# A change to a kernel

A Trainium2 kernel in Tile. Each change is traced through the code before it is run; then its result is given, and at the end why.

## The reference

~~~python
import jax, jax.numpy as jnp
from jax import lax
import numpy as np
D_MODEL = 1024
BATCH = 1
SEQ = 1024
DEPTH = 2
FOX_HEADS = 8
FOX_HEAD_DIM = 64
FOX_WIDTH = FOX_HEADS * FOX_HEAD_DIM
RET_HEADS = 4
RET_HEAD_DIM = 128
RET_WIDTH = RET_HEADS * RET_HEAD_DIM
MIX_WIDTH = FOX_WIDTH + RET_WIDTH
IN_COLS = 3 * FOX_WIDTH + FOX_HEADS + 4 * RET_WIDTH
D_FF = 4 * D_MODEL
Q_BLOCK = 128
RET_CHUNK = 128
ROPE_BASE = 10000.0
LN_EPS = 1e-5
GN_EPS = 1e-5
DEEPNORM_ALPHA = (2 * DEPTH) ** 0.25
DEEPNORM_BETA = (8 * DEPTH) ** -0.25
kernel_name = "fox_retention_hybrid_deepnorm"
SPLITS = [FOX_WIDTH, 2 * FOX_WIDTH, 3 * FOX_WIDTH, 3 * FOX_WIDTH + FOX_HEADS,
          3 * FOX_WIDTH + FOX_HEADS + RET_WIDTH, 3 * FOX_WIDTH + FOX_HEADS + 2 * RET_WIDTH,
          3 * FOX_WIDTH + FOX_HEADS + 3 * RET_WIDTH]
def layernorm(x, g, b):
    xf = x.astype(jnp.float32)
    mu = jnp.mean(xf, axis=-1, keepdims=True)
    var = jnp.mean(jnp.square(xf - mu), axis=-1, keepdims=True)
    y = (xf - mu) * lax.rsqrt(var + LN_EPS)
    return (y * g + b).astype(x.dtype)
def rotary(x):
    s, d = x.shape[1], x.shape[-1]
    half = d // 2
    inv_freq = ROPE_BASE ** (-jnp.arange(half, dtype=jnp.float32) / half)
    ang = jnp.arange(s, dtype=jnp.float32)[:, None] * inv_freq[None, :]
    cos = jnp.cos(ang)[None, :, None, :]
    sin = jnp.sin(ang)[None, :, None, :]
    x1, x2 = x[..., :half].astype(jnp.float32), x[..., half:].astype(jnp.float32)
    return jnp.concatenate([x1 * cos - x2 * sin, x1 * sin + x2 * cos], axis=-1).astype(x.dtype)
def fox_attention(q, k, v, log_f):
    b, s, h, d = q.shape
    n_blocks = s // Q_BLOCK
    scale = d ** -0.5
    c = jnp.cumsum(log_f.astype(jnp.float32), axis=1).transpose(0, 2, 1)
    qb = q.reshape(b, n_blocks, Q_BLOCK, h, d).transpose(1, 0, 2, 3, 4)
    cb = c.reshape(b, h, n_blocks, Q_BLOCK).transpose(2, 0, 1, 3)
    key_pos = jnp.arange(s)
    def block(args):
        i, q_i, c_i = args
        scores = jnp.einsum('bqhd,bkhd->bhqk', q_i, k).astype(jnp.float32) * scale
        bias = c_i[..., :, None] - c[..., None, :]
        q_pos = i * Q_BLOCK + jnp.arange(Q_BLOCK)
        causal = key_pos[None, :] <= q_pos[:, None]
        logits = jnp.where(causal, scores + bias, -jnp.inf)
        p = jax.nn.softmax(logits, axis=-1)
        return jnp.einsum('bhqk,bkhd->bqhd', p.astype(v.dtype), v)
    out = lax.map(block, (jnp.arange(n_blocks), qb, cb))
    return out.transpose(1, 0, 2, 3, 4).reshape(b, s, h * d)
def retention_chunkwise(q, k, v, gamma):
    b, s, h, dk = q.shape
    dv = v.shape[-1]
    n_chunks = s // RET_CHUNK
    log_g = jnp.log(gamma)
    idx = jnp.arange(RET_CHUNK, dtype=jnp.float32)
    diff = idx[:, None] - idx[None, :]
    decay_mask = jnp.where(diff >= 0,
                           jnp.exp(log_g[:, None, None] * jnp.maximum(diff, 0.0)), 0.0)
    xi = jnp.exp(log_g[:, None] * (idx + 1.0))[..., None]
    zeta = jnp.exp(log_g[:, None] * (RET_CHUNK - 1.0 - idx))[..., None]
    chunk_decay = jnp.exp(log_g * RET_CHUNK)[:, None, None]
    def to_chunks(t):
        return t.reshape(b, n_chunks, RET_CHUNK, h, t.shape[-1]).transpose(1, 0, 3, 2, 4)
    def step(state, inp):
        q_i, k_i, v_i = inp
        inner = jnp.einsum('bhqd,bhkd->bhqk', q_i, k_i) * decay_mask
        o = (jnp.einsum('bhqk,bhkv->bhqv', inner, v_i)
             + jnp.einsum('bhqd,bhdv->bhqv', q_i * xi, state))
        state = chunk_decay * state + jnp.einsum('bhkd,bhkv->bhdv', k_i * zeta, v_i)
        return state, o
    state0 = jnp.zeros((b, h, dk, dv), jnp.float32)
    _, out = lax.scan(step, state0, (to_chunks(q), to_chunks(k), to_chunks(v)))
    return out.transpose(1, 0, 3, 2, 4).reshape(b, s, h, dv)
def head_groupnorm(x, g):
    xf = x.astype(jnp.float32)
    mu = jnp.mean(xf, axis=-1, keepdims=True)
    var = jnp.mean(jnp.square(xf - mu), axis=-1, keepdims=True)
    return ((xf - mu) * lax.rsqrt(var + GN_EPS) * g).astype(x.dtype)
def hybrid_layer(x, w_in, w_out, w_ff1, w_ff2, ln1_g, ln1_b, ln2_g, ln2_b, b_forget, ret_gn_g, gamma):
    b, s, _ = x.shape
    proj = jnp.einsum('bsd,dc->bsc', x, w_in)
    fq, fk, fv, f_logit, rq, rk, rv, rg = jnp.split(proj, SPLITS, axis=-1)
    fshape = (b, s, FOX_HEADS, FOX_HEAD_DIM)
    log_f = jax.nn.log_sigmoid((f_logit + b_forget).astype(jnp.float32))
    fox_out = fox_attention(fq.reshape(fshape), fk.reshape(fshape), fv.reshape(fshape), log_f)
    rshape = (b, s, RET_HEADS, RET_HEAD_DIM)
    q_r = rotary(rq.reshape(rshape))
    k_r = rotary(rk.reshape(rshape)) * (RET_HEAD_DIM ** -0.5)
    ret = retention_chunkwise(q_r, k_r, rv.reshape(rshape), gamma)
    ret = head_groupnorm(ret, ret_gn_g).reshape(b, s, RET_WIDTH).astype(x.dtype)
    ret_out = jax.nn.silu(rg) * ret
    mixed = jnp.concatenate([fox_out.astype(x.dtype), ret_out], axis=-1)
    mix = jnp.einsum('bsc,cd->bsd', mixed, w_out)
    x = layernorm(DEEPNORM_ALPHA * x + mix, ln1_g, ln1_b)
    hid = jnp.square(jax.nn.relu(jnp.einsum('bsd,df->bsf', x, w_ff1)))
    ff = jnp.einsum('bsf,fd->bsd', hid, w_ff2)
    return layernorm(DEEPNORM_ALPHA * x + ff, ln2_g, ln2_b)
def setup_inputs(seed: int = 0) -> dict:
    key = jax.random.key(seed)
    ks = jax.random.split(key, 12)
    f32 = jnp.float32
    x = jax.random.normal(ks[0], (BATCH, SEQ, D_MODEL), f32)
    w_in = jax.random.normal(ks[1], (DEPTH, D_MODEL, IN_COLS), f32) * D_MODEL ** -0.5
    col = jnp.arange(IN_COLS)
    is_value = (((col >= SPLITS[1]) & (col < SPLITS[2]))
                | ((col >= SPLITS[5]) & (col < SPLITS[6])))
    w_in = w_in * jnp.where(is_value, DEEPNORM_BETA, 1.0).astype(f32)
    w_out = jax.random.normal(ks[2], (DEPTH, MIX_WIDTH, D_MODEL), f32) * (MIX_WIDTH ** -0.5 * DEEPNORM_BETA)
    w_ff1 = jax.random.normal(ks[3], (DEPTH, D_MODEL, D_FF), f32) * (D_MODEL ** -0.5 * DEEPNORM_BETA)
    w_ff2 = jax.random.normal(ks[4], (DEPTH, D_FF, D_MODEL), f32) * (D_FF ** -0.5 * DEEPNORM_BETA)
    ln1_g = 1.0 + 0.02 * jax.random.normal(ks[5], (DEPTH, D_MODEL), f32)
    ln1_b = 0.02 * jax.random.normal(ks[6], (DEPTH, D_MODEL), f32)
    ln2_g = 1.0 + 0.02 * jax.random.normal(ks[7], (DEPTH, D_MODEL), f32)
    ln2_b = 0.02 * jax.random.normal(ks[8], (DEPTH, D_MODEL), f32)
    b_forget = jax.random.uniform(ks[9], (DEPTH, FOX_HEADS), f32, 1.0, 5.0)
    ret_gn_g = 1.0 + 0.02 * jax.random.normal(ks[10], (DEPTH, RET_HEADS, RET_HEAD_DIM), f32)
    return {"x": x, "w_in": w_in, "w_out": w_out, "w_ff1": w_ff1, "w_ff2": w_ff2,
            "ln1_g": ln1_g, "ln1_b": ln1_b, "ln2_g": ln2_g, "ln2_b": ln2_b,
            "b_forget": b_forget, "ret_gn_g": ret_gn_g}
def reference(x, w_in, w_out, w_ff1, w_ff2, ln1_g, ln1_b, ln2_g, ln2_b, b_forget, ret_gn_g):
    gamma = 1.0 - jnp.exp2(-5.0 - jnp.arange(RET_HEADS, dtype=jnp.float32))
    for layer in range(DEPTH):
        x = hybrid_layer(x, w_in[layer], w_out[layer], w_ff1[layer], w_ff2[layer],
                         ln1_g[layer], ln1_b[layer], ln2_g[layer], ln2_b[layer],
                         b_forget[layer], ret_gn_g[layer], gamma)
    return x
_drawn_inputs = setup_inputs
def setup_inputs(seed=0):
    import zlib
    import numpy as np
    out = dict(_drawn_inputs(seed))
    spreads = {}
    factors = {'ret_gn_g': 8.0}
    for name, (base, spread) in spreads.items():
        noise = np.random.default_rng([zlib.crc32(name.encode()), seed]).standard_normal(out[name].shape)
        drawn = base * np.exp(spread * noise) if base else spread * noise
        out[name] = __import__('jax').numpy.asarray(drawn.astype(out[name].dtype))
    for name, factor in factors.items():
        out[name] = (out[name] * factor).astype(out[name].dtype)
    return out
~~~

## The kernel

This version passes the check below. Parts that the changes do not touch are left out, as marked.

~~~python
from contextlib import ExitStack
import numpy as np
import concourse.bass as bass
import concourse.tile as tile
from concourse import mybir
from concourse._compat import with_exitstack
F32 = mybir.dt.float32
F32R = mybir.dt.float32r
BF16 = mybir.dt.bfloat16
AF = mybir.ActivationFunctionType
ALU = mybir.AluOpType
PSUM = bass.MemoryType.PSUM
DRAM = bass.MemoryType.DRAM
P = 128
S = 1024
D = 1024
L = 2
FH, FD = 8, 64
RH, RD = 4, 128
NT = S // P
C_FQ, C_FK, C_FV = 0, 512, 1024
C_RQ, C_RK, C_RV, C_RG = 1544, 2056, 2568, 3080
ALPHA = (2 * L) ** 0.25
EPS = 1e-5
# ... lines 25 to 34 stand in the diff
    ang = np.arange(S, dtype=np.float32)[:, None] * inv.astype(np.float32)[None, :]
    rope = np.stack([np.cos(ang), np.sin(ang)], axis=1).astype(np.float32)
    eye = np.eye(P, dtype=np.float32)
    j, i = np.meshgrid(np.arange(P), np.arange(P), indexing="ij")
    keep = (j <= i).astype(np.float32)
# ... lines 40 to 49 left out
def hybrid_trunk(ctx: ExitStack, tc, x, w_in, w_out, w_ff1, w_ff2, ln1_g, ln1_b, ln2_g, ln2_b,
                 b_forget, ret_gn_g, cst_d, rope_d, out):
    nc = tc.nc
    A, V, G, PE, SP = nc.scalar, nc.vector, nc.gpsimd, nc.tensor, nc.sync
    cp = ctx.enter_context(tc.tile_pool(name="cp", bufs=1))
    act = ctx.enter_context(tc.tile_pool(name="act", bufs=ACT_SLOTS))
    wp = ctx.enter_context(tc.tile_pool(name="wp", bufs=RING))
    dp = ctx.enter_context(tc.tile_pool(name="dp", bufs=1, space=DRAM))
    ps_mm = ctx.enter_context(tc.tile_pool(name="psmm", bufs=2, space=PSUM))
    ps_qk = ctx.enter_context(tc.tile_pool(name="psqk", bufs=2, space=PSUM))
    ps_tr = ctx.enter_context(tc.tile_pool(name="pstr", bufs=2, space=PSUM))
    ps_pv = ctx.enter_context(tc.tile_pool(name="pspv", bufs=2, space=PSUM))
    cst = cp.tile([P, 576], F32, tag="cst", name="cst")
    SP.dma_start(cst, cst_d)
    ident = cst[:, 0:128]
    keep2 = cst[:, 128:384]
    gq = cst[:, 512:544]
    gk = cst[:, 544:576]
    ibf = cp.tile([P, P], BF16, tag="ibf", name="ibf")
    V.tensor_copy(ibf, ident)
    mbf = cp.tile([P, P], BF16, tag="mbf", name="mbf")
# ... lines 71 to 77 stand in the diff
    v_d = dp.tile([S, FH, 2, FD], F32R, tag="v_d", name="v_d")
    c_d = dp.tile([FH, S], F32, tag="c_d", name="c_d")
    r_d = dp.tile([S, RH * RD], F32, tag="r_d", name="r_d")
    x_d = dp.tile([S, D], F32, tag="x_d", name="x_d")
    uid = [0]
    def nm(s):
        uid[0] += 1
        return f"{s}_{uid[0]}"
    rot = [0]
    def bank():
        rot[0] += 1
# ... lines 89 to 94 stand in the diff
            V.tensor_tensor(lo, src, hi.bitcast(F32), op=ALU.subtract)
        else:
            A.mul(hi, src, scale)
            V.scalar_tensor_tensor(lo, src, scale, hi.bitcast(F32), op0=ALU.mult, op1=ALU.subtract)
    specs, order = {}, []
    def spec(key, ap):
        specs[key] = ap
        order.append(key)
    for l in range(L):
        wi = w_in[l].rearrange("(k p) c -> p k c", p=P)
        wo = w_out[l].rearrange("(k p) c -> p k c", p=P)
        w1 = w_ff1[l].rearrange("(k p) c -> p k c", p=P)
# ... lines 107 to 111 left out
        for r in range(2):
            for name, c0 in (("rq", C_RQ), ("rk", C_RK), ("rg", C_RG), ("rv", C_RV)):
                block((name, r), c0 + 256 * r, 256)
        for p in range(FH // 2):
            for name, c0 in (("fq", C_FQ), ("fk", C_FK)):
                spec((l, name, p), wi[:, :, c0 + 128 * p : c0 + 128 * p + 128])
# ... lines 118 to 130 stand in the diff
        key = order[emitted[0]]
        emitted[0] += 1
        src = specs[key]
        _, kk, cc = src.shape
        st = wp.tile([P, kk, cc], F32, tag="wst", name=nm("wst"), bufs=2)
        SP.dma_start(st, src)
        hi = wp.tile([P, kk, cc], F32R, tag="whi", name=nm("whi"))
        lo = wp.tile([P, kk, cc], F32R, tag="wlo", name=nm("wlo"))
        split(hi, lo, st)
        loaded[key] = (hi, lo)
    def weight(*key):
        while emitted[0] < min(len(order), place[key] + 1 + AHEAD):
            load_next()
        return loaded.pop(key)
    def mm3(ps, lhs, rhs, ks, first=True, last=True):
        n = len(ks)
        for i, k in enumerate(ks):
            for j, (a, b) in enumerate(((1, 0), (0, 1), (0, 0))):
                PE.matmul(ps, lhs(a, k), rhs(b, k), start=first and i == 0 and j == 0,
                          stop=last and i == n - 1 and j == 2)
# ... lines 151 to 154 left out
        def tile(self, part, g, h):
            key = (part, g, h)
            if key not in self.t:
                self.t[key] = self.pool.tile([P, 4, 512], F32R, tag=self.tag, name=nm(self.tag))
            return self.t[key]
        def at(self, part, k, t0, n):
            t = self.t[(part, k // 4, t0 // 512)]
            return t[:, k % 4, t0 % 512 : t0 % 512 + n]
    def transpose_in(dst, src, tt, groups=2):
        for g in range(groups):
            tr = ps_tr.tile([P, 4, P], F32, tag="tr", name=nm("tr"))
            for j in range(4):
                PE.transpose(tr[:, j, :], src[:, (4 * g + j) * P : (4 * g + j + 1) * P], ident)
            o = (tt % 4) * P
            split(dst.tile(0, g, tt // 4)[:, :, o : o + P], dst.tile(1, g, tt // 4)[:, :, o : o + P], tr)
    def rstd_of(pool, mv, n):
        sd = pool.tile([P, n], F32, tag="sd", name=nm("sd"), bufs=2)
        G.tensor_scalar(sd, mv[:, :, 1], EPS, 1.0, op0=ALU.add, op1=ALU.mult)
        rs = pool.tile([P, n], F32, tag="rs", name=nm("rs"), bufs=2)
        G.tensor_tensor(rs, sd, half[:, 0:n], op=ALU.pow)
# ... lines 175 to 205 stand in the diff
        z = pool.tile([P, NT, FH], F32, tag="z", name=nm("z"), bufs=1)
        for tt in range(NT):
            ps = bank()
            mm3(ps[:, 0:264], lambda a, k: xT.at(a, k, tt * P, P), lambda b, k: wv[k // 4][b][:, k % 4, :], range(8))
            store(ps[:, 0:256], tt, 1, 4)
            V.tensor_tensor(z[:, tt, :], ps[:, 256:264], bf, op=ALU.add)
        return z
    def forget_sums(z, pool):
# ... lines 214 to 217 left out
        na, e, u, d, ru, ln, sp = (t(s) for s in ("f_na", "f_e", "f_u", "f_d", "f_ru", "f_ln", "f_sp"))
        V.scalar_tensor_tensor(na, zf, -1.0, zf, op0=ALU.mult, op1=ALU.min)
        A.activation(e, na, AF.Exp)
        V.tensor_scalar(u, e, 1.0, None, op0=ALU.add)
        V.scalar_tensor_tensor(d, u, -1.0, e, op0=ALU.add, op1=ALU.subtract)
        V.reciprocal(ru, u)
        A.activation(ln, u, AF.Ln)
        V.tensor_tensor(d, d, ru, op=ALU.mult)
# ... lines 226 to 239 stand in the diff
            for tp in range(NT // 2):
                ps = bank()
                for j in range(2):
# ... lines 243 to 250 stand in the diff
                rb = pool.tile([P, 2, 2, 2, 64], F32, tag="rb", name=nm("rb"), bufs=2)
                for j in range(2):
                    tt = 2 * tp + j
                    for h in range(2):
                        sc = gt[:, tt * RH + 2 * r + h : tt * RH + 2 * r + h + 1]
                        for o, tab in ((ra, cos), (rb, sin)):
                            V.scalar_tensor_tensor(o[:, j, h], p4[:, j, h], sc,
                                                   tab[:, tt, :].unsqueeze(1).broadcast_to([P, 2, 64]),
                                                   op0=ALU.mult, op1=ALU.mult)
                nat = pool.tile([P, 2, 2, 2, 64], F32, tag="n" + name, name=nm("n" + name), bufs=4 if natural is not None else 2)
                for j in range(2):
                    G.tensor_tensor(nat[:, j, :, 0, :], ra[:, j, :, 0, :], rb[:, j, :, 1, :], op=ALU.subtract)
# ... lines 263 to 275 stand in the diff
        kT = rotate("rk", gk, kn)
        gates = []
        for tp, ps in project("rg"):
            gt = pool.tile([P, 2, 256], F32, tag="gt", name=nm("gt"), bufs=4)
            A.activation(gt.rearrange("p a b -> p (a b)"), ps, AF.Silu)
# ... lines 281 to 327 stand in the diff
                ps = ps_mm.tile([P, 512], F32, tag="mm", name=nm("mm"))
# ... lines 329 to 339 stand in the diff
            t = pool.tile([P, RH * RD], F32, tag="rl", name=nm("rl"), bufs=1)
# ... lines 341 to 350 stand in the diff
            for part in range(2):
                kt = pool.tile([P, S], F32R, tag=f"ks{part}", name=nm("ks"), bufs=2)
# ... lines 353 to 421 stand in the diff
            cos = pool.tile([P, NT, 64], F32, tag="cos", name=nm("cos"))
# ... lines 423 to 467 stand in the diff
            if c < 4:
                return mix[c][:, part, t0 : t0 + n]
            return mr.at(part, c - 4, t0, n)
        with tc.tile_pool(name=f"p3_{l}", bufs=1) as pool:
            acc = []
            for tp in range(NT // 2):
                if tp == 0:
                    a = pool.tile([P, 2, D], F32, tag="acc", name=nm("acc"))
# ... lines 476 to 480 left out
            lg = pool.tile([P, D], F32, tag="lg", name=nm("lg"))
            lb = pool.tile([P, D], F32, tag="lb", name=nm("lb"))
# ... lines 483 to 488 left out
                        x1T.t[(part, g, hf)] = pool.tile([P, 4, 512], F32R, tag="x1T", name=nm("x1T"), bufs=8)
            stats = pool.tile([P, NT, 2, 6], F32, tag="stats", name=nm("stats"))
            for dq in range(4):
                w = {g: weight(l, "wo", dq, g) for g in (1, 0)}
                for tp in range(NT // 2):
# ... lines 494 to 497 left out
                    zz = acc[tp][:, :, 256 * dq : 256 * dq + 256]
                    V.scalar_tensor_tensor(zz, zz, ALPHA, ps.rearrange("p (j n) -> p j n", j=2), op0=ALU.mult, op1=ALU.add)
                    if dq % 2 == 1:
                        for j in range(2):
                            V.bn_stats(stats[:, 2 * tp + j, dq // 2, :], acc[tp][:, j, 512 * (dq // 2) : 512 * (dq // 2) + 512])
# ... lines 503 to 555 stand in the diff
        layer(l, xT, nxt)
        xT = nxt
_INS = ['x', 'w_in', 'w_out', 'w_ff1', 'w_ff2', 'ln1_g', 'ln1_b', 'ln2_g', 'ln2_b', 'b_forget', 'ret_gn_g']
def kernel(**inputs):
# ... lines 560 to 563 left out
    def put(name, a):
        arrays[name] = a
        args.append(nc.dram_tensor(name, a.shape, mybir.dt.from_np(a.dtype), kind="ExternalInput").ap())
# ... lines 567 to 572 left out
    args.append(nc.dram_tensor("out_0_dram", (S, D), F32, kind="ExternalOutput").ap())
# ... lines 574 to 577 left out
~~~

## The check

Each version is built for the chip and then run in the instruction-level simulator with its race detector on. The run must end, and the outputs must be finite and agree with the reference within bounds. A version can fail by a data race, a semaphore race, a deadlock, NaN or inf, wrong values, a read of memory that it has not written, or a refusal by the build. The simulator fills memory that was never written with NaN and refuses most reads of bytes that still belong to an earlier tile. Tile gives a tile its slot at its first write; tiles of one tag take their slots in the order in which the code first writes them, while other ready work may be reordered; a deadlock over slots is found when the kernel is built.

## Change 1, to the kernel above

~~~diff
--- before.py
+++ after.py
@@ -25,10 +25,20 @@
 NEG = -1.0e30
 BIG = 3.0e38
 NM = 32
-CH = 2
+CHUNKS = [[2 * c, 2 * c + 1] for c in range(14)] + [[28, 29, 30, 31]]
+CUT1 = 0
+CUT2 = 0
+CUT_FROM = 5
+LN_LAG = 1
+TR_LAG = 2
 ACT_SLOTS = 11
 RING = 4
 AHEAD = 2
+SC_BUFS = 4
+PT_BUFS = 3
+DEPTH = 1
+LAG = 2
+FILL = (16, 16, 16, 16, 16, 16, 8, 8)
 def _consts():
     half = RD // 2
     inv = np.float32(10000.0) ** (-np.arange(half, dtype=np.float32) / np.float32(half))
@@ -71,7 +81,7 @@
     V.tensor_copy(mbf, cst[:, 384:512])
     half = cp.tile([P, 2], F32, tag="half", name="half")
     V.memset(half, -0.5)
-    ones = cp.tile([FH, S], F32, tag="ones", name="ones")
+    ones = cp.tile([FH, 512], F32, tag="ones", name="ones")
     V.memset(ones, 1.0)
     q_d = dp.tile([FH, 2, FD, S], F32R, tag="q_d", name="q_d")
     k_d = dp.tile([FH, 2, FD, S], F32R, tag="k_d", name="k_d")
@@ -89,6 +99,22 @@
         if rot[0] % 2:
             return ps_mm.tile([P, 512], F32, tag="mm", name=nm("mm"))
         return ps_qk.tile([P, 512], F32, tag="qk", name=nm("qk"))
+    waiting = []
+    def defer(n, fn):
+        waiting.append([n, fn])
+    def tick():
+        now = []
+        for it in waiting:
+            it[0] -= 1
+            if it[0] <= 0:
+                now.append(it)
+        for it in now:
+            waiting.remove(it)
+        for it in now:
+            it[1]()
+    def settle():
+        while waiting:
+            tick()
     def split(hi, lo, src, scale=1.0):
         if scale == 1.0:
             A.copy(hi, src)
@@ -118,13 +144,12 @@
         for dq in range(4):
             for g in (1, 0):
                 spec((l, "wo", dq, g), wo[:, 4 * g : 4 * g + 4, 256 * dq : 256 * dq + 256])
-        for c in range(NM // CH + 1):
-            if c < NM // CH:
-                for m in range(CH * c, CH * c + CH):
+        for i, c in enumerate(CHUNKS):
+            for cc in CHUNKS[0:2] if i == 0 else CHUNKS[i + 1 : i + 2]:
+                for m in cc:
                     spec((l, "w1", m), w1[:, :, P * m : P * m + P])
-            if c > 0:
-                for m in range(CH * (c - 1), CH * c):
-                    spec((l, "w2", m), w_ff2[l][P * m : P * m + P, :].unsqueeze(1))
+            for m in c:
+                spec((l, "w2", m), w_ff2[l][P * m : P * m + P, :].unsqueeze(1))
     place = {k: n for n, k in enumerate(order)}
     loaded, emitted = {}, [0]
     def load_next():
@@ -175,31 +200,35 @@
         nb = pool.tile([P, n], F32, tag="nb", name=nm("nb"), bufs=2)
         V.scalar_tensor_tensor(nb, mv[:, :, 0], -1.0, rs, op0=ALU.mult, op1=ALU.mult)
         return rs, nb
-    def layernorm(pool, z, st, g, b):
+    def layernorm(pool, z, st, g, b, cut=0):
         mv = pool.tile([P, 1, 2], F32, tag="mv", name=nm("mv"), bufs=2)
         V.bn_aggr(mv[:, 0, :], st)
         rs, nb = rstd_of(pool, mv, 1)
         A.activation(z, z, AF.Identity, bias=nb, scale=rs)
         V.tensor_tensor(z, z, g, op=ALU.mult)
-        V.tensor_tensor(z[:, 0:512], z[:, 0:512], b[:, 0:512], op=ALU.add)
-        G.tensor_tensor(z[:, 512:1024], z[:, 512:1024], b[:, 512:1024], op=ALU.add)
+        if cut:
+            V.tensor_tensor(z[:, 0:cut], z[:, 0:cut], b[:, 0:cut], op=ALU.add)
+        G.tensor_tensor(z[:, cut:D], z[:, cut:D], b[:, cut:D], op=ALU.add)
     def rows(ap, n):
         return ap.partition_broadcast(n)
-    def project_values(l, xT, pool):
+    def project_values(l, xT, pool, prepare):
         wv = [weight(l, "va", g) for g in range(2)]
         def store(ps, t0, nt, h0):
             vt = pool.tile([P, nt, 4, 2, FD], F32R, tag="vt", name=nm("vt"), bufs=2)
-            src = ps.rearrange("p (t h d) -> p t h d", t=nt, h=4)
-            split(vt[:, :, :, 0, :], vt[:, :, :, 1, :], src)
+            src = ps.rearrange("p (a b d) -> p a b d", b=2, d=FD)
+            v4 = vt.rearrange("p t (a b) s d -> p (t a) (b s) d", b=2)
+            split(v4[:, :, 0:4:3, :], v4[:, :, 1:3, :], src)
             dst = v_d[t0 * P : (t0 + nt) * P, h0 : h0 + 4, :, :]
             SP.dma_start(dst.rearrange("(t p) h s d -> p t (h s d)", p=P).bitcast(F32),
                          vt.rearrange("p t h s d -> p t (h s d)").bitcast(F32))
         for tp in range(NT // 2):
+            prepare(tp + 1)
             ps = bank()
             for j in range(2):
                 mm3(ps[:, 256 * j : 256 * j + 256], lambda a, k: xT.at(a, k, (2 * tp + j) * P, P),
                     lambda b, k: wv[k // 4][b][:, k % 4, :], range(8))
             store(ps, 2 * tp, 2, 0)
+            tick()
         wv = [weight(l, "vb", g) for g in range(2)]
         bf = pool.tile([P, FH], F32, tag="bf", name=nm("bf"), bufs=1)
         SP.dma_start(bf, rows(b_forget[l], P))
@@ -226,14 +255,16 @@
         V.tensor_tensor(ln, ln, d, op=ALU.subtract)
         V.scalar_tensor_tensor(sp, zf, 0.0, ln, op0=ALU.min, op1=ALU.subtract)
         sums = pool.tile([FH, S], F32, tag="f_c", name=nm("f_c"), bufs=1)
-        for g in range(2):
-            tr = ps_tr.tile([FH, 512], F32, tag="tr", name=nm("tr"))
-            for j in range(4):
-                tt = 4 * g + j
-                PE.transpose(tr[:, j * P : (j + 1) * P], sp[:, tt * FH : (tt + 1) * FH], ident)
-            V.tensor_tensor_scan(sums[:, 512 * g : 512 * g + 512], ones[:, 0:512], tr,
-                                 0.0 if g == 0 else sums[:, 511:512], op0=ALU.mult, op1=ALU.subtract)
-        SP.dma_start(c_d, sums)
+        def finish():
+            for g in range(2):
+                tr = ps_tr.tile([FH, 512], F32, tag="tr", name=nm("tr"))
+                for j in range(4):
+                    tt = 4 * g + j
+                    PE.transpose(tr[:, j * P : (j + 1) * P], sp[:, tt * FH : (tt + 1) * FH], ident)
+                V.tensor_tensor_scan(sums[:, 512 * g : 512 * g + 512], ones, tr,
+                                     0.0 if g == 0 else sums[:, 511:512], op0=ALU.mult, op1=ALU.subtract)
+            SP.dma_start(c_d, sums)
+        defer(2, finish)
     def retention(l, r, xT, pool, cos, sin, gn):
         def project(name):
             w = [weight(l, (name, r), g) for g in range(2)]
@@ -243,8 +274,17 @@
                     mm3(ps[:, 256 * j : 256 * j + 256], lambda a, k: xT.at(a, k, (2 * tp + j) * P, P),
                         lambda b, k: w[k // 4][b][:, k % 4, :], range(8))
                 yield tp, ps
+                tick()
         def rotate(name, gt, natural):
             trans = []
+            def turn(nat):
+                tr = ps_tr.tile([P, 2, 2, P], F32, tag="tr", name=nm("tr"))
+                for h in range(2):
+                    for j in range(2):
+                        PE.transpose(tr[:, h, j, :], nat[:, j, h].rearrange("p a d -> p (a d)"), ident)
+                tq = pool.tile([P, 2, 2, P], F32, tag="t" + name, name=nm("t" + name), bufs=4)
+                A.copy(tq, tr)
+                trans.append(tq)
             for tp, ps in project(name):
                 p4 = ps.rearrange("p (t h a d) -> p t h a d", t=2, h=2, a=2)
                 ra = pool.tile([P, 2, 2, 2, 64], F32, tag="ra", name=nm("ra"), bufs=2)
@@ -263,13 +303,7 @@
                     G.tensor_tensor(nat[:, j, :, 1, :], ra[:, j, :, 1, :], rb[:, j, :, 0, :], op=ALU.add)
                 if natural is not None:
                     natural.append(nat)
-                tr = ps_tr.tile([P, 2, 2, P], F32, tag="tr", name=nm("tr"))
-                for h in range(2):
-                    for j in range(2):
-                        PE.transpose(tr[:, h, j, :], nat[:, j, h].rearrange("p a d -> p (a d)"), ident)
-                tq = pool.tile([P, 2, 2, P], F32, tag="t" + name, name=nm("t" + name), bufs=4)
-                A.copy(tq, tr)
-                trans.append(tq)
+                defer(2, lambda nat=nat: turn(nat))
             return trans
         qT = rotate("rq", gq, None)
         kn = []
@@ -281,47 +315,53 @@
             for j in range(2):
                 G.tensor_tensor(gt[:, j, :], gt[:, j, :], gn[:, 256 * r : 256 * r + 256], op=ALU.mult)
             gates.append(gt)
-        state = None
+        states = {}
+        def scores(tp, j, vt):
+            tt = 2 * tp + j
+            pa = ps_tr.tile([P, 512], F32, tag="tr", name=nm("tr"))
+            for h in range(2):
+                PE.matmul(pa[:, h * P : h * P + P], kT[tp][:, h, j, :], qT[tp][:, h, j, :], start=True, stop=True)
+            if tt < NT - 1:
+                for h in range(2):
+                    PE.matmul(pa[:, 256 + h * P : 256 + h * P + P], kn[tp][:, j, h].rearrange("p a d -> p (a d)"),
+                              vt[:, j, h, :], start=True, stop=True)
+            inner = pool.tile([P, 256], F32, tag="inner", name=nm("inner"), bufs=2)
+            V.tensor_tensor(inner, pa[:, 0:256], keep2, op=ALU.mult)
+            if tt < NT - 1:
+                states[tt + 1] = pool.tile([P, 256], F32, tag="state", name=nm("state"), bufs=3)
+                if tt == 0:
+                    V.tensor_copy(states[1], pa[:, 256:512])
+                else:
+                    V.tensor_tensor(states[tt + 1], states[tt], pa[:, 256:512], op=ALU.add)
+            return inner
+        def outputs(tp, j, vt, inner):
+            tt = 2 * tp + j
+            po = ps_pv.tile([P, 512], F32, tag="pv", name=nm("pv"))
+            for h in range(2):
+                hs = slice(h * P, h * P + P)
+                PE.matmul(po[:, hs], inner[:, hs], vt[:, j, h, :], start=True, stop=tt == 0)
+                if tt > 0:
+                    PE.matmul(po[:, hs], qT[tp][:, h, j, :], states[tt][:, hs], start=False, stop=True)
+            st = pool.tile([P, 2, 6], F32, tag="rst", name=nm("rst"), bufs=2)
+            mv = pool.tile([P, 2, 2], F32, tag="rmv", name=nm("rmv"), bufs=2)
+            for h in range(2):
+                V.bn_stats(st[:, h, :], po[:, h * P : h * P + P])
+                V.bn_aggr(mv[:, h, :], st[:, h, :])
+            rs, nb = rstd_of(pool, mv, 2)
+            on = pool.tile([P, 256], F32, tag="on", name=nm("on"), bufs=2)
+            for h in range(2):
+                hs = slice(h * P, h * P + P)
+                A.activation(on[:, hs], po[:, hs], AF.Identity, bias=nb[:, h : h + 1], scale=rs[:, h : h + 1])
+            G.tensor_tensor(on, on, gates[tp][:, j, :], op=ALU.mult)
+            SP.dma_start(r_d[tt * P : tt * P + P, 256 * r : 256 * r + 256], on)
+        def core(tp, vt):
+            inner = [scores(tp, j, vt) for j in range(2)]
+            defer(1, lambda: [outputs(tp, j, vt, inner[j]) for j in range(2)])
         for tp, ps in project("rv"):
-            vt = pool.tile([P, 2, 2, P], F32, tag="rvt", name=nm("rvt"), bufs=2)
+            vt = pool.tile([P, 2, 2, P], F32, tag="rvt", name=nm("rvt"), bufs=3)
             A.copy(vt.rearrange("p a b c -> p (a b c)"), ps)
-            for j in range(2):
-                tt = 2 * tp + j
-                pa = ps_tr.tile([P, 512], F32, tag="tr", name=nm("tr"))
-                for h in range(2):
-                    PE.matmul(pa[:, h * P : h * P + P], kT[tp][:, h, j, :], qT[tp][:, h, j, :], start=True, stop=True)
-                if tt < NT - 1:
-                    for h in range(2):
-                        PE.matmul(pa[:, 256 + h * P : 256 + h * P + P], kn[tp][:, j, h].rearrange("p a d -> p (a d)"),
-                                  vt[:, j, h, :], start=True, stop=True)
-                inner = pool.tile([P, 256], F32, tag="inner", name=nm("inner"), bufs=2)
-                V.tensor_tensor(inner, pa[:, 0:256], keep2, op=ALU.mult)
-                old = state
-                if tt < NT - 1:
-                    state = pool.tile([P, 256], F32, tag="state", name=nm("state"), bufs=2)
-                    if old is None:
-                        V.tensor_copy(state, pa[:, 256:512])
-                    else:
-                        V.tensor_tensor(state, old, pa[:, 256:512], op=ALU.add)
-                po = ps_pv.tile([P, 512], F32, tag="pv", name=nm("pv"))
-                for h in range(2):
-                    hs = slice(h * P, h * P + P)
-                    PE.matmul(po[:, hs], inner[:, hs], vt[:, j, h, :], start=True, stop=old is None)
-                    if old is not None:
-                        PE.matmul(po[:, hs], qT[tp][:, h, j, :], old[:, hs], start=False, stop=True)
-                st = pool.tile([P, 2, 6], F32, tag="rst", name=nm("rst"), bufs=2)
-                mv = pool.tile([P, 2, 2], F32, tag="rmv", name=nm("rmv"), bufs=2)
-                for h in range(2):
-                    V.bn_stats(st[:, h, :], po[:, h * P : h * P + P])
-                    V.bn_aggr(mv[:, h, :], st[:, h, :])
-                rs, nb = rstd_of(pool, mv, 2)
-                on = pool.tile([P, 256], F32, tag="on", name=nm("on"), bufs=2)
-                for h in range(2):
-                    hs = slice(h * P, h * P + P)
-                    A.activation(on[:, hs], po[:, hs], AF.Identity, bias=nb[:, h : h + 1], scale=rs[:, h : h + 1])
-                G.tensor_tensor(on, on, gates[tp][:, j, :], op=ALU.mult)
-                SP.dma_start(r_d[tt * P : tt * P + P, 256 * r : 256 * r + 256], on)
-    def project_qk(l, p, xT, pool):
+            defer(2, lambda tp=tp, vt=vt: core(tp, vt))
+    def project_qk(l, p, xT):
         for name, dst, scale in (("fq", q_d, FD**-0.5), ("fk", k_d, 1.0)):
             w = weight(l, name, p)
             for hf in range(2):
@@ -329,11 +369,12 @@
                 for k in range(8):
                     mm3(ps, lambda a, k: w[a][:, k, :], lambda b, k: xT.at(b, k, 512 * hf, 512), [k], k == 0, k == 7)
                     yield
-                ev = pool.tile([P, 2, 512], F32R, tag="ev", name=nm("ev"), bufs=1)
+                ev = wp.tile([P, 2, 512], F32R, tag="ev", name=nm("ev"), bufs=1)
                 split(ev[:, 0, :], ev[:, 1, :], ps, scale)
                 for a in range(2):
                     SP.dma_start(dst[2 * p + a, :, :, 512 * hf : 512 * hf + 512].rearrange("s d n -> d s n").bitcast(F32),
                                  ev[64 * a : 64 * a + 64].bitcast(F32))
+                tick()
                 yield
     def ret_transposes(mr, pool):
         for tt in range(NT):
@@ -341,10 +382,9 @@
             SP.dma_start(t, r_d[tt * P : tt * P + P, :])
             transpose_in(mr, t, tt, groups=1)
             yield
-    def attention(p, pool, vpad, mix, fill):
-        pv = [ps_pv.tile([P, 512], F32, tag="pv", name=nm("pv")) for _ in range(2)]
-        for e in range(2):
-            h = 2 * p + e
+    def attention(pool, mixes, fill):
+        pv, heads, pvq = {}, {}, []
+        def load(h):
             qs = pool.tile([P, S], F32R, tag="qs", name=nm("qs"), bufs=2)
             SP.dma_start(qs.bitcast(F32), q_d[h].rearrange("s d n -> (s d) n").bitcast(F32))
             ks = []
@@ -353,69 +393,104 @@
                 for a in range(2):
                     SP.dma_start(kt[64 * a : 64 * a + 64].bitcast(F32), k_d[h, part].bitcast(F32))
                 ks.append(kt)
-            vp = vpad[e]
-            for a in range(2):
-                SP.dma_start(vp[:, :, a, 64 * e : 64 * e + 64].bitcast(F32),
-                             v_d[:, h, a, :].rearrange("(t p) d -> p t d", p=P).bitcast(F32))
+            vp = pool.tile([P, NT, P], F32R, tag="vp", name=nm("vp"), bufs=2)
+            SP.dma_start(vp.bitcast(F32), v_d[:, h].rearrange("(t p) s d -> p t (s d)", p=P).bitcast(F32))
             ncb = pool.tile([P, S], F32, tag="ncb", name=nm("ncb"), bufs=1)
             SP.dma_start(ncb, rows(c_d[h], P))
             ref = pool.tile([P, 4], F32, tag="ref", name=nm("ref"), bufs=2)
             G.tensor_scalar(ref, ncb.rearrange("p (a b) -> p a b", b=256)[:, :, 0], -1.0, 1.0, op0=ALU.mult, op1=ALU.mult)
-            for qq in range(4):
-                n = 256 * (qq + 1)
-                rel = pool.tile([P, S], F32, tag="rel", name=nm("rel"), bufs=2)
-                G.tensor_scalar(rel[:, 0:n], ncb[:, 0:n], ref[:, qq : qq + 1], 1.0, op0=ALU.add, op1=ALU.mult)
-                probs = []
-                for rb in (2 * qq, 2 * qq + 1):
-                    ne = (rb + 1) * P
-                    sc = pool.tile([P, S], F32, tag="sc", name=nm("sc"), bufs=3)
-                    mx = None
-                    for c0 in range(0, n, 512):
-                        w = min(512, n - c0)
-                        we = min(w, ne - c0)
-                        ps = ps_qk.tile([P, 512], F32, tag="qk", name=nm("qk"))
-                        last = c0 + w == n
-                        for part in range(2):
-                            PE.matmul(ps[:, 0:w], qs[:, rb * P : rb * P + P], ks[part][:, c0 : c0 + w],
-                                      start=part == 0, stop=part == 1 and not last)
-                        if last:
-                            o = rb * P - c0
-                            PE.matmul(ps[:, o : o + P], ibf, mbf, start=False, stop=True)
-                        m2 = pool.tile([P, 1], F32, tag="mx", name=nm("mx"), bufs=6)
-                        V.tensor_tensor_reduce(out=sc[:, c0 : c0 + we], in0=ps[:, 0:we], in1=rel[:, c0 : c0 + we], scale=-1.0,
-                                               scalar=BIG if mx is None else mx, op0=ALU.add, op1=ALU.min, accum_out=m2)
-                        mx = m2
-                    sm = pool.tile([P, 1], F32, tag="sm", name=nm("sm"), bufs=4)
-                    A.activation(sc[:, 0:ne], sc[:, 0:ne], AF.Exp, bias=mx, scale=-1.0, accum_out=sm)
-                    ri = pool.tile([P, 1], F32, tag="ri", name=nm("ri"), bufs=4)
-                    V.reciprocal(ri, sm)
-                    G.tensor_scalar(sc[:, 0:ne], sc[:, 0:ne], ri, 1.0, op0=ALU.mult, op1=ALU.mult)
-                    probs.append(sc)
-                for jp in range(qq + 1):
-                    diag = jp == qq
-                    tr = ps_tr.tile([P, 4, P], F32, tag="tr", name=nm("tr"))
-                    js = (2 * jp + 1, 2 * jp) if diag else (2 * jp, 2 * jp + 1)
-                    for i, j in enumerate(js):
-                        for rb in range(2):
-                            if diag and i == 0 and rb == 0:
-                                continue
-                            PE.transpose(tr[:, 2 * i + rb, :], probs[rb][:, j * P : j * P + P], ident)
-                    pt = [pool.tile([P, 4, P], F32R, tag=f"pt{a}", name=nm("pt"), bufs=3) for a in range(2)]
-                    f = 1 if diag else 0
-                    if diag:
-                        for a in range(2):
-                            G.memset(pt[a][:, 0, :].bitcast(F32), 0.0)
-                    split(pt[0][:, f:4, :], pt[1][:, f:4, :], tr[:, f:4, :])
-                    o = pv[qq // 2][:, (qq % 2) * 256 : (qq % 2) * 256 + 256]
-                    for i, j in enumerate(js):
-                        for s, (a, b) in enumerate(((1, 0), (0, 1), (0, 0))):
-                            PE.matmul(o, vp[:, j, a, :], pt[b][:, 2 * i : 2 * i + 2, :],
-                                      start=e == 0 and qq % 2 == 0 and jp == 0 and i == 0 and s == 0,
-                                      stop=e == 1 and qq % 2 == 1 and diag and i == 1 and s == 2)
-                if e == 1 and qq % 2 == 1:
-                    hs = slice(512 * (qq // 2), 512 * (qq // 2) + 512)
-                    split(mix[:, 0, hs], mix[:, 1, hs], pv[qq // 2])
-                fill(qq + 1)
+            heads[h] = (qs, ks, ncb, ref, vp)
+        def front(h, qq):
+            if h not in heads:
+                load(h)
+            qs, ks, ncb, ref, _ = heads[h]
+            n = 256 * (qq + 1)
+            rel = pool.tile([P, S], F32, tag="rel", name=nm("rel"), bufs=2)
+            G.tensor_scalar(rel[:, 0:n], ncb[:, 0:n], ref[:, qq : qq + 1], 1.0, op0=ALU.add, op1=ALU.mult)
+            probs = []
+            for rb in (2 * qq, 2 * qq + 1):
+                ne = (rb + 1) * P
+                sc = pool.tile([P, S], F32, tag="sc", name=nm("sc"), bufs=SC_BUFS)
+                mx = None
+                for c0 in range(0, n, 512):
+                    w = min(512, n - c0)
+                    we = min(w, ne - c0)
+                    ps = ps_qk.tile([P, 512], F32, tag="qk", name=nm("qk"))
+                    last = c0 + w == n
+                    for part in range(2):
+                        PE.matmul(ps[:, 0:w], qs[:, rb * P : rb * P + P], ks[part][:, c0 : c0 + w],
+                                  start=part == 0, stop=part == 1 and not last)
+                    if last:
+                        o = rb * P - c0
+                        PE.matmul(ps[:, o : o + P], ibf, mbf, start=False, stop=True)
+                    m2 = pool.tile([P, 1], F32, tag="mx", name=nm("mx"), bufs=6)
+                    V.tensor_tensor_reduce(out=sc[:, c0 : c0 + we], in0=ps[:, 0:we], in1=rel[:, c0 : c0 + we], scale=-1.0,
+                                           scalar=BIG if mx is None else mx, op0=ALU.add, op1=ALU.min, accum_out=m2)
+                    mx = m2
+                sm = pool.tile([P, 1], F32, tag="sm", name=nm("sm"), bufs=4)
+                A.activation(sc[:, 0:ne], sc[:, 0:ne], AF.Exp, bias=mx, scale=-1.0, accum_out=sm)
+                ri = pool.tile([P, 1], F32, tag="ri", name=nm("ri"), bufs=4)
+                V.reciprocal(ri, sm)
+                G.tensor_scalar(sc[:, 0:ne], sc[:, 0:ne], ri, 1.0, op0=ALU.mult, op1=ALU.mult)
+                probs.append(sc)
+            return probs
+        def back(h, qq, probs):
+            for jp in range(qq + 1):
+                diag = jp == qq
+                tr = ps_tr.tile([P, 4, P], F32, tag="tr", name=nm("tr"))
+                js = (2 * jp + 1, 2 * jp) if diag else (2 * jp, 2 * jp + 1)
+                for i, j in enumerate(js):
+                    for rb in range(2):
+                        if diag and i == 0 and rb == 0:
+                            continue
+                        PE.transpose(tr[:, 2 * i + rb, :], probs[rb][:, j * P : j * P + P], ident)
+                pt = [pool.tile([P, 4, P], F32R, tag=f"pt{a}", name=nm("pt"), bufs=PT_BUFS) for a in range(2)]
+                f = 1 if diag else 0
+                if diag:
+                    for a in range(2):
+                        G.memset(pt[a][:, 0, :].bitcast(F32), 0.0)
+                split(pt[0][:, f:4, :], pt[1][:, f:4, :], tr[:, f:4, :])
+                pvq.append((h, qq, jp, js, pt))
+                if len(pvq) > LAG:
+                    values(*pvq.pop(0))
+        def values(h, qq, jp, js, pt):
+            p, e = h // 2, h % 2
+            diag = jp == qq
+            hq = qq // 2
+            if (h, hq) not in pv:
+                pv[(h, hq)] = ps_pv.tile([P, 512], F32, tag="pv", name=nm("pv"))
+            ob = pv[(h, hq)]
+            vp = heads[h][4]
+            for i, j in enumerate(js):
+                for b in range(2):
+                    PE.matmul(ob[:, (qq % 2) * 256 : (qq % 2) * 256 + 256], vp[:, j, :], pt[b][:, 2 * i : 2 * i + 2, :],
+                              start=qq % 2 == 0 and jp == 0 and i == 0 and b == 0,
+                              stop=qq % 2 == 1 and diag and i == 1 and b == 1)
+            if qq % 2 == 1 and diag:
+                if p not in mixes:
+                    mixes[p] = act.tile([P, 2, S], F32R, tag="act", name=nm("mix"))
+                m = mixes[p]
+                own = slice(64 * e, 64 * e + 64)
+                oth = slice(64 - 64 * e, 128 - 64 * e)
+                hs = slice(512 * hq, 512 * hq + 512)
+                ot = pool.tile([P, 512], F32, tag="ot", name=nm("ot"), bufs=2)
+                A.copy(ot, ob)
+                ox = pool.tile([P, 512], F32, tag="ox", name=nm("ox"), bufs=2)
+                SP.dma_start(ox[own], ot[oth])
+                V.tensor_tensor(ot[own], ot[own], ox[own], op=ALU.add)
+                split(m[own, 0, hs], m[own, 1, hs], ot[own])
+        steps = [(h, qq) for h in range(FH) for qq in range(4)]
+        pend = []
+        for st in steps:
+            pend.append((st, front(*st)))
+            if len(pend) > DEPTH:
+                (h, qq), probs = pend.pop(0)
+                back(h, qq, probs)
+            fill(*st)
+        for (h, qq), probs in pend:
+            back(h, qq, probs)
+        while pvq:
+            values(*pvq.pop(0))
     def layer(l, xT, nxt):
         src = x if l == 0 else x_d
         with tc.tile_pool(name=f"p1_{l}", bufs=1) as pool:
@@ -423,45 +498,48 @@
             sin = pool.tile([P, NT, 64], F32, tag="sin", name=nm("sin"))
             rp = rope_d.rearrange("(t p) s d -> p t s d", p=P)
             gn = pool.tile([P, RH * RD], F32, tag="gn", name=nm("gn"))
+            staged = {}
+            def fetch(tp):
+                xs = act.tile([P, 2, D], F32, tag="act", name=nm("xs"))
+                for j in range(2):
+                    SP.dma_start(xs[:, j, :], x[(2 * tp + j) * P : (2 * tp + j + 1) * P, :])
+                staged[tp] = xs
+            def prepare(tp):
+                if l == 0 and tp < NT // 2:
+                    for j in range(2):
+                        transpose_in(xT, staged[tp][:, j, :], 2 * tp + j)
             if l == 0:
-                for tp in range(NT // 2):
-                    xs = act.tile([P, 2, D], F32, tag="act", name=nm("xs"))
-                    for j in range(2):
-                        SP.dma_start(xs[:, j, :], x[(2 * tp + j) * P : (2 * tp + j + 1) * P, :])
-                    for j in range(2):
-                        transpose_in(xT, xs[:, j, :], 2 * tp + j)
+                fetch(0)
+                load_next()
+                load_next()
+                for tp in range(1, NT // 2):
+                    fetch(tp)
+                prepare(0)
             SP.dma_start(cos, rp[:, :, 0, :])
             SP.dma_start(sin, rp[:, :, 1, :])
             SP.dma_start(gn, rows(ret_gn_g[l].rearrange("h d -> (h d)"), P))
-            z = project_values(l, xT, pool)
+            z = project_values(l, xT, pool, prepare)
             forget_sums(z, pool)
             for r in range(2):
                 retention(l, r, xT, pool, cos, sin, gn)
-        mix = []
+            for _ in project_qk(l, 0, xT):
+                pass
+            settle()
+        mix = {}
         mr = Tokens(act, "act")
         with tc.tile_pool(name=f"p2_{l}", bufs=1) as pool:
-            vpad = []
-            for e in range(2):
-                vp = pool.tile([P, NT, 2, P], F32R, tag=f"vp{e}", name=nm("vp"))
-                V.memset(vp[:, :, :, 64 * (1 - e) : 64 * (1 - e) + 64].bitcast(F32), 0.0)
-                vpad.append(vp)
-            for _ in project_qk(l, 0, xT, pool):
-                pass
             def rest():
                 for p in range(1, FH // 2):
-                    yield from project_qk(l, p, xT, pool)
+                    yield from project_qk(l, p, xT)
                 yield from ret_transposes(mr, pool)
             work = rest()
-            def fill(n):
-                for _ in range(2 * n):
+            done = [0, 0.0]
+            def fill(h, qq):
+                done[1] += FILL[h] * (qq + 1) / 10
+                while done[0] < done[1]:
+                    done[0] += 1
                     next(work, None)
-            for p in range(FH // 2):
-                m = act.tile([P, 2, S], F32R, tag="act", name=nm("mix"))
-                attention(p, pool, vpad, m, fill)
-                mix.append(m)
-                if p == FH // 2 - 2:
-                    for _ in range(36 * (p + 1)):
-                        pass
+            attention(pool, mix, fill)
             for _ in work:
                 pass
         def mixed(part, c, t0, n):
@@ -503,53 +581,70 @@
                     if dq == 3:
                         for j in range(2):
                             tt = 2 * tp + j
-                            layernorm(pool, acc[tp][:, j, :], stats[:, tt], lg, lb)
-                            transpose_in(x1T, acc[tp][:, j, :], tt)
+                            zt = acc[tp][:, j, :]
+                            defer(LN_LAG, lambda zt=zt, tt=tt: (
+                                layernorm(pool, zt, stats[:, tt], lg, lb, CUT1),
+                                defer(TR_LAG, lambda: transpose_in(x1T, zt, tt))))
+                        tick()
             lg2 = pool.tile([P, D], F32, tag="lg", name=nm("lg"))
             lb2 = pool.tile([P, D], F32, tag="lb", name=nm("lb"))
             SP.dma_start(lg2, rows(ln2_g[l], P))
             SP.dma_start(lb2, rows(ln2_b[l], P))
             stats2 = pool.tile([P, NT, 2, 6], F32, tag="stats2", name=nm("stats2"))
-            def ff1(m):
-                w = weight(l, "w1", m)
-                hid = act.tile([P, 2, S], F32R, tag="act", name=nm("hid"))
-                for hf in range(2):
-                    hs = slice(512 * hf, 512 * hf + 512)
-                    ps = bank()
-                    mm3(ps, lambda a, k: w[a][:, k, :], lambda b, k: x1T.at(b, k, 512 * hf, 512), range(8))
-                    r = pool.tile([P, 512], F32, tag="relu", name=nm("relu"), bufs=1)
-                    A.activation(r, ps, AF.Relu)
-                    A.activation(hid[:, 0, hs], r, AF.Square)
-                    G.tensor_tensor(r, r, r, op=ALU.mult)
-                    V.tensor_tensor(hid[:, 1, hs], r, hid[:, 0, hs].bitcast(F32), op=ALU.subtract)
-                return hid
-            def ff2(c, hids):
-                w = [weight(l, "w2", CH * c + i) for i in range(CH)]
+            ws, hid = {}, {}
+            def ff1(m, hf):
+                if hf == 0:
+                    ws[m] = weight(l, "w1", m)
+                    hid[m] = act.tile([P, 2, S], F32R, tag="act", name=nm("hid"))
+                w = ws[m]
+                hs = slice(512 * hf, 512 * hf + 512)
+                ps = bank()
+                mm3(ps, lambda a, k: w[a][:, k, :], lambda b, k: x1T.at(b, k, 512 * hf, 512), range(8))
+                r = pool.tile([P, 512], F32, tag="relu", name=nm("relu"), bufs=1)
+                A.activation(r, ps, AF.Relu)
+                A.activation(hid[m][:, 0, hs], r, AF.Square)
+                G.tensor_tensor(r, r, r, op=ALU.mult)
+                V.tensor_tensor(hid[m][:, 1, hs], r, hid[m][:, 0, hs].bitcast(F32), op=ALU.subtract)
+                tick()
+            def ff2(ms):
+                w = {m: weight(l, "w2", m) for m in ms}
+                final = ms[-1] == NM - 1
                 for tt in range(NT):
                     z = acc[tt // 2][:, tt % 2, :]
                     for dh in range(2):
                         ds_ = slice(512 * dh, 512 * dh + 512)
                         ps = bank()
-                        mm3(ps, lambda a, f: hids[f][:, a, tt * P : tt * P + P], lambda b, f: w[f][b][:, 0, ds_], range(CH))
-                        if c == 0:
+                        mm3(ps, lambda a, f: hid[f][:, a, tt * P : tt * P + P], lambda b, f: w[f][b][:, 0, ds_], ms)
+                        if ms[0] == 0:
                             V.scalar_tensor_tensor(z[:, ds_], z[:, ds_], ALPHA, ps, op0=ALU.mult, op1=ALU.add)
                         else:
                             V.tensor_tensor(z[:, ds_], z[:, ds_], ps, op=ALU.add)
-                        if c == NM // CH - 1:
+                        if final:
                             V.bn_stats(stats2[:, tt, dh, :], z[:, ds_])
-                    if c == NM // CH - 1:
-                        layernorm(pool, z, stats2[:, tt], lg2, lb2)
-                        if nxt is None:
-                            SP.dma_start(out[tt * P : tt * P + P, :], z)
-                        else:
-                            SP.dma_start(x_d[tt * P : tt * P + P, :], z)
-                            transpose_in(nxt, z, tt)
-            prev = None
-            for c in range(NM // CH + 1):
-                cur = [ff1(m) for m in range(CH * c, CH * c + CH)] if c < NM // CH else None
-                if prev is not None:
-                    ff2(c - 1, prev)
-                prev = cur
+                    if final:
+                        def end(z=z, tt=tt):
+                            layernorm(pool, z, stats2[:, tt], lg2, lb2, CUT2 if tt < CUT_FROM or nxt is not None else 512)
+                            if nxt is None:
+                                SP.dma_start(out[tt * P : tt * P + P, :], z)
+                            else:
+                                SP.dma_start(x_d[tt * P : tt * P + P, :], z)
+                                defer(TR_LAG, lambda: transpose_in(nxt, z, tt))
+                        defer(LN_LAG, end)
+                        tick()
+                if final and nxt is None:
+                    settle()
+            for hf in range(2):
+                for c in CHUNKS[0:2]:
+                    for m in c:
+                        ff1(m, hf)
+                if hf == 0:
+                    settle()
+            for i, c in enumerate(CHUNKS):
+                if i > 0 and i + 1 < len(CHUNKS):
+                    for m in CHUNKS[i + 1]:
+                        for hf in range(2):
+                            ff1(m, hf)
+                ff2(c)
     xT = Tokens(act, "act")
     for l in range(L):
         nxt = Tokens(act, "act") if l + 1 < L else None
~~~

### Trace

1. Hunks in order.
- Constants: `CHUNKS`, cuts, lags, `SC_BUFS = 4`, `LAG = 2`, `FILL`. `ones` shrinks to 512 columns.
- `defer`/`tick`/`settle` add a delay queue. The weight order follows `CHUNKS` (tags wst, whi, wlo).
- `layernorm` gets `cut`. `project_values` calls `prepare`, and `store` writes vt as hi,lo / lo,hi by head parity.
- `forget_sums`, `turn`, `core`, `outputs` are deferred. state and rvt have 3 slots.
- `ev` moves from the phase pool to `wp`.
- Attention splits into load/front/back/values. It has one `vp` per head, one pv bank per (head, half), new `ot`/`ox`, and `mixes` in act.
- `layer`: xs is staged, `project_qk(l, 0, xT)` moves to phase 1, and `fill(h, qq)` is paced by `FILL`.
- Feed-forward: deferred norms and transposes, `ff1(m, hf)`, and a last chunk of four.

2. Delay queue. Does a callback run twice or get lost? Items leave `waiting` before they run, and items added meanwhile start counting at the next tick. Phase 1 ends with `settle()` inside its pool. Closed.

3. Weight ring, RING 4. `ff1` holds w1 0 to 3 across both halves. `weight(l, "w1", 2)` and `weight(l, "w1", 3)` also emit w2 0 and 1, whose whi writes wait for w1 0. That slot is freed by the matmuls of `ff1(0, 1)`, which need only x1T, w1 0 (already loaded) and a bank. No cycle. The last chunk takes four w2 tiles, all of the ring and no more.

4. Act slots at the start, 11 of 8192 bytes. Four xs plus four xT halves make 8. `prepare(2)` adds four, but xs 0 and 1 are already consumed. Fits.

5. Retention. `core(tp)` runs at the tick of tp+1. At the next tick `core(tp+1)` precedes `outputs(tp)` in the code, with inner at bufs=2. Does the third inner write lock? It waits for the matmul of `outputs(tp, 0)`, which needs inner 0, an older state and a pv bank, none behind the blocked write. The fourth state, with 3 slots, waits for `outputs(0, 1)` in the same way. Other ready work may proceed, so this closes. vt lives for three trips and has 3 slots. nat of "rq" lives for two and has 2.

6. Value layout. `v4[:, :, 0:4:3, :]` takes slots 0 and 3: the hi of an even head at s=0, the hi of an odd head at s=1. lo fills slots 1 and 2. Then `vp[:, j, :]` as lhsT puts the hi product in partitions 64e to 64e+63 and the lo product in the other half. `SP.dma_start(ox[own], ot[oth])` moves the other half, and the add takes both inputs at one start partition, so they share a quadrant. Both pt parts are multiplied. Values are right.

7. PSUM flags. Each (head, half) owns a bank. `start` holds at the even qq, first product only; the odd qq uses the other columns, whose bits are clear, so it overwrites first. The Trainium skill's PSUM page allows one clearing matmul followed by groups on disjoint columns. Closed.

8. SBUF in phase 2. cp is 2304 + 256 + 256 + 32 + 2048 = 4896. act is 90112. wp is wst 2·4224 + whi 4·4224 + wlo 4·4224 + ev 4096 = 46336. The pool holds qs 8192, ks 16384, vp 8192, ncb 4096, rel 8192, sc 16384, pt 12288, ot 4096, ox 4096, rl 2048 = 83968. The sum is 225312, plus small tiles. The same sum before the change is 6944 + 90112 + 42240 + 83968 = 223264, already above 208 KiB, so the build of the passing code does not stop at that figure. Growth is 2048, and the total is below 224 KiB (229376). Phase 3 has lines left out, so its total cannot be formed with certainty.

9. Fill pacing. Who writes q_d and k_d of a head before `load(h)` reads them? `project_qk` yields 8 times in `for k in range(8)` and once after the DMA, for 2 names times 2 halves: 9·4 = 36 steps per pair. The removed `range(36 * (p + 1))` agrees. `rest()` starts at p=1, so steps 1 to 36 are pair 1. The DMA writes are:
- step 9: fq half 0
- step 18: fq half 1
- step 27: fk half 0
- step 36: fk half 1

10. Steps taken. `done[1] += FILL[h] * (qq + 1) / 10`. Head 0 adds 1.6 + 3.2 + 4.8 + 6.4 = 16, and head 1 adds 16 more. The loop `while done[0] < done[1]` reaches 32, or 33 if the float sum rounds up. The next entry of `steps` is (2, 0): `front(2, 0)` runs before `fill(2, 0)`, finds head 2 absent and calls `load(2)`.

11. Is the last key write of pair 1 made by then? It is step 36, and 33 at most have run. `load(2)` issues `SP.dma_start(kt[64 * a : 64 * a + 64].bitcast(F32), k_d[h, part].bitcast(F32))`, all 1024 columns of k_d[2]. Columns 512 to 1023 are written by code traced later. Dependencies follow program order, so the later write is made to wait for this read, not the reverse. Scheduling cannot repair it. The earlier pace was `2 * n` with n = 1 to 4, so 20 per head and 40 per pair, more than 36.

12. Could something else have written these bytes? In layer 0, k_d has only received pair 0, heads 0 and 1, from phase 1, and steps up to 33. k_d[2, :, :, 512:1024] is DRAM never written. The bytes are used: `front(2, 2)` multiplies `ks[part][:, c0 : c0 + w]` with c0 = 512, w = 256. Had it not stopped there, NaN would reach the scores.

13. Later pairs. Before head 4, 64 steps have run against 72 needed. Before head 6, 96 against 108, so fk half 0 of pair 3 (step 99) is missing too. In layer 1 the same reads would return layer 0's keys. The shortfall grows.

14. Deadlock through mix[3]? xT holds 8 slots and mixes 0 to 2 hold 3, so mix[3] waits for the last xT matmul at step 108. Those matmuls use ps_mm, ev and the weight ring. The ev of fk half 0 drains to k_d after `load(6)`, whose slots free with heads 4 and 5. No dependency on mix[3] appears, so the build finds no cycle here.

15. Feed-forward end. hid 28 to 31 and the first half of nxt are live together, and the second half of nxt waits for the tt=7 matmuls, which do not depend on those transposes. x1T for tt 0 to 3 is traced before `ff1(m, 0)`, because the dq=3 ticks of tp 2 and 3 fire them. `settle()` precedes hf=1. Closed.

16. Weighing. The slot orders and space show no earlier build failure in the printed lines. The certain fault on every schedule is `load(2)` in layer 0 reading the upper half of k_d[2] before any instruction has written it. The forecast is a read of never-written memory. The same fault might instead be reported as NaN where those keys are consumed, which is the second possibility.

Verdict before the run: it reads memory that it has not written, or goes out of bounds (chance of passing: 3 in 100).

### Result

The version produced NaN or inf.

~~~text
NonfiniteError: k_d_89 has 32768 nan elements, 50%
~~~

## Trying a fix

Steps 9 to 12 already found this fault. `load(2)` reads `k_d[2, 0]`, 64 by 1024 elements, after at most 33 of pair 1's 36 steps. Its unwritten columns 512 to 1023 make 64 · 512 = 32768 elements, the message's 50%. `FILL` must supply 36 steps per pair.

~~~diff
--- before.py
+++ after.py
@@ -39,5 +39,5 @@
 DEPTH = 1
 LAG = 2
-FILL = (16, 16, 16, 16, 16, 16, 8, 8)
+FILL = (18, 18, 18, 18, 18, 18, 8, 8)
 def _consts():
     half = RD // 2
~~~

Heads 2, 4 and 6 now load after at least 36, 72 and 108 steps, in both layers. A float sum slightly below an integer still takes that step, because the loop tests `done[0] < done[1]`. No tile is added. The main risk is a fault hidden so far: layer 0's last deferred transposes read `acc` only in layer 1's ticks, though the build accepted that order. Slot order around `mr` and `mix[3]` moves slightly. Chance of passing: 80 in 100.

The patched version passed the check.

The pass bears out that 18 steps per head put each pair's last key write before its load; the patched version was not run on a chip. The patch cures the fault and gives up nothing the change set out to do. The order of `acc`'s late transposes did not fail. The try's "36 steps per pair" is needed only as a running total over heads 0 to 5, since `FILL` gives heads 6 and 7 just 8 each. `load(h)` still has no guard of its own: a `FILL` that runs fewer than 36, 72 or 108 steps before heads 2, 4 or 6 would bring the fault back.

## Why change 1 failed

The deciding rule is that a producer must be traced before its reader, since dependencies follow program order and no schedule moves a later write ahead. The old fill of `2 * n` ran 40 steps per pair, more than it needed, and that protected the passing kernel. A chip would be harmed: arbitrary DRAM bytes in layer 0, layer 0's keys in layer 1.

The trace in hindsight. Steps 9 to 12 decided it, and their counts hold. Step 16 put a report of never-written memory first and NaN second; the run gave the NaN one, named on `k_d` itself.

Step 3 is false in two places. "whose whi writes wait for w1 0": w2 1 takes the slot of w1 1. "all of the ring and no more": in layer 0, `AHEAD = 2` also emits two tiles past w2 31, which wait for slots.

Step 13's shortfalls before heads 4 and 6 also hold; the patched version's 72 and 108 steps remove both.

The build succeeded, so step 8's space and step 14's absence of a cycle held. Step 14's reason is false, though: mix[3] needs only one slot, and the xT tiles of group 0, half 0 are read last at step 94 (key half 0 of pair 3, k = 3). The last xT matmul of all is at step 107, and step 108 only splits and stores.

Step 15 overstates one wait: four hid tiles, the four tiles of nxt's first half and `acc` 1 to 3 fill the 11 slots, so one tile of nxt's second half can take the slot of `acc` 1, and the other three have to wait. Step 8 partly rested on left-out lines.

To carry over. When a generator that writes DRAM is paced by a new fill schedule, count its steps up to each load of what it writes, and compare with the step that performs the last write of that region.
